# A change to a kernel

A Trainium2 kernel in raw Bass. Each change is traced through the code before it is run; then its result is given, and at the end why.

## The inputs

From the reference program:

~~~python
D_MODEL = 1024
BATCH = 1
SEQ = 512
DEPTH = 2
N_MEM = 256
HEAD_DIM = 64
ROPE_DIM = HEAD_DIM // 4
ROPE_THETA = 500000.0
RMS_EPS = 1e-6
N_TOK_HEADS = 12
N_MEM_HEADS = 4
MIX_WIDTH = (N_TOK_HEADS + N_MEM_HEADS) * HEAD_DIM
MEM_Q = N_MEM_HEADS * HEAD_DIM
D_FF = ((8 * D_MODEL // 3 + 255) // 256) * 256
Q_BLOCK = 128
DSA_KV_RANK = 128
DSA_NOPE = HEAD_DIM - ROPE_DIM
IDX_HEADS = 8
IDX_DIM = 64
DSA_TOPK_MAX = 256
DSA_COLS = [N_TOK_HEADS * HEAD_DIM, DSA_KV_RANK, ROPE_DIM,
            IDX_HEADS * IDX_DIM, IDX_DIM, IDX_HEADS, MEM_Q]
NSA_GROUPS = 2
NSA_HPG = N_TOK_HEADS // NSA_GROUPS
CMP_LEN = 32
CMP_STRIDE = 16
CMP_HIDDEN = 128
SLC_LEN = 64
SLC_TOP_MAX = 16
WIN = 512
NSA_Q_BLOCK = 64
FORCE_SCORE = 1e9
NSA_KV = NSA_GROUPS * HEAD_DIM
NSA_COLS = [N_TOK_HEADS * HEAD_DIM, NSA_KV, NSA_KV, NSA_KV, NSA_KV, NSA_KV, NSA_KV,
            N_TOK_HEADS * 3, MEM_Q]
N_A = (DEPTH + 1) // 2
N_B = DEPTH // 2
N_MIXERS = 2
N_GLA_LAYERS = (DEPTH + 1) // 2
def setup_inputs(seed=0):
    out = dict(first_inputs(seed))
    for name, value in second_inputs(seed + 1).items():
        if name != "x":
            out[name + "_2"] = value
    return out
def setup_inputs(seed=0):
    import zlib
    import numpy as np
    out = dict(_drawn_inputs(seed))
    spreads = {}
    factors = {'mem_norm': 8.0,
     'dsa_ckv_norm': 4.453,
     'nsa_cmp_pos_k': 64.0,
     'gla_b_gate_up_2': 8.0,
     'swa_sinks_2': 8.0,
     'ffn_norm': 3.913,
     'nsa_cmp_pos_v': 5.606,
     'nsa_cmp_k_w1': 4.038,
     'nsa_cmp_k_w2': 3.84}
    for name, (base, spread) in spreads.items():
        noise = np.random.default_rng([zlib.crc32(name.encode()), seed]).standard_normal(out[name].shape)
        drawn = base * np.exp(spread * noise) if base else spread * noise
        out[name] = __import__('jax').numpy.asarray(drawn.astype(out[name].dtype))
    for name, factor in factors.items():
        out[name] = (out[name] * factor).astype(out[name].dtype)
    return out
~~~

## The kernel

This version passes the check below. Parts that the changes do not touch are left out, as marked.

~~~python
from contextlib import ExitStack
import numpy as np
import concourse.bass as bass
from concourse import mybir
F32 = mybir.dt.float32
F32R = mybir.dt.float32r
BF16 = mybir.dt.bfloat16
I32 = mybir.dt.int32
ALU = mybir.AluOpType
ACT = mybir.ActivationFunctionType
AX = mybir.AxisListType
P = 128
SEQ, D, N_MEM, DEPTH = 512, 1024, 256, 2
KT = D // P
# ... lines 15 to 17 left out
RANK, IDX_HEADS, IDX_DIM, TOPK = 128, 8, 64, 128
# ... lines 19 to 23 left out
GLA_HEADS, GLA_CHUNK = 4, 64
N_CHUNK = SEQ // GLA_CHUNK
# ... lines 26 to 33 left out
GAINS = ["attn0", "attn1", "ffn0", "ffn1", "final", "mem0", "mem1", "mixpre0", "mixpre1", "mixpost0",
# ... lines 35 to 44 left out
def plan():
# ... lines 46 to 76 left out
    return [j for job in jobs for j in ([job, (inverse_of(job[0]), 0)] if job[0].startswith("sum.") and
                                        "mlppre" not in job[0] else [job])]
# ... lines 79 to 81 left out
for _n, (_name, _c) in enumerate(JOBS):
# ... lines 83 to 89 left out
for _late in ["inv.ffn0", "inv.attn1", "inv.ffn1", "inv.mixpre0", "inv.x"] + [f"goinv{h}" for h in range(4)]:
    INVERSES.insert(INVERSES.index("inv.mixpost0"), _late)
INVERSES.insert(INVERSES.index("inv.mixpost1"), "inv.mixpre1")
# ... lines 93 to 98 stand in the diff
FIRST = {
         "mlppre0": "mup00.0", "mixpre1": "sk", "mlppre1": "mup10.0"}
SUMS = ["attn0", "mem", "ffn0", "attn1", "ffn1", "final", "mixpost0", "mlppre0", "mlppost0",
        "mixpre1", "mixpost1", "mlppre1", "mlppost1"]
SUMMED = ["mixpost0", "mlppost0", "mixpost1", "mlppost1"]
UNITS = [("dsa", 48), ("mem0", 16), ("nsa0", 54), ("nsa1", 54), ("mem1", 16), ("swa0", 32), ("swa1", 32)]
UNIT0 = {n: sum(c for _, c in UNITS[:k]) for k, (n, _) in enumerate(UNITS)}
STAGED = {"dsa": 0, "mem0": 12, "nsa0": 16, "nsa1": 22, "mem1": 28, "swa0": 32, "swa1": 40}
# ... lines 107 to 125 left out
def attention_stream(eng, passes, begin, pair_of_heads):
    for n, (kind, pairs, pair) in enumerate(passes):
        per = PER_PAIR[kind]
        follow = passes[n + 1] if n + 1 < len(passes) else None
# ... lines 130 to 147 left out
def program(nc, A):
    with ExitStack() as ctx:
        def sb(name, shape, dt=F32, where=ctx):
            return where.enter_context(nc.sbuf_tensor(name, shape, dt))
        def sem(name):
            return ctx.enter_context(nc.semaphore(name))
# ... lines 154 to 245 left out
        with ExitStack() as s:
            sq_q = sb("sq_q", [P, KT, SEQ], where=s)
            sk = sb("sk", [P, SEQ], where=s)
# ... lines 249 to 256 left out
        with ExitStack() as s:
            m = sb("m", [P, KT, SEQ], where=s)
            with ExitStack() as s2:
                gained = sb("gained", [P, KT // 2, SEQ], where=s2)
# ... lines 261 to 264 left out
        h_hi = sb("h_hi", [P, KT, SEQ], F32R)
        h_lo = sb("h_lo", [P, KT, SEQ], F32R)
        tmp = sb("tmp", [P, 2, SEQ])
        sq = sb("sq", [P, 2, SEQ])
        sqacc = sb("sqacc", [P, SEQ])
# ... lines 270 to 274 left out
        ident = sb("ident", [P, P])
# ... lines 276 to 303 left out
        bank = [ctx.enter_context(nc.psum_tensor(f"bank{b}", [P, SEQ], F32)) for b in range(8)]
        score_bank, probT_bank, o_bank = bank[2:4] + bank[0:2], bank[4:6], bank[6:8]
# ... lines 306 to 309 left out
        def index_bank(n):
            return bank[2 + n % 6]
        late_sum_bank, late_inverse_bank = bank[6], bank[7]
        rstd_late = spare
        x_root_bank, gate_bank = bank[5], bank[2:5] + bank[6:7]
        def concat_of(n):
            return (cat_hi, cat_lo) if n < 2 else (h_hi, h_lo)
# ... lines 317 to 322 stand in the diff
        raw_loaded = [sem(f"raw_loaded{b}") for b in range(RAW)]
        hi_ready, lo_ready = sem("hi_ready"), sem("lo_ready")
# ... lines 325 to 333 left out
        gate_normed, silu_done, up_normed = sem("gate_normed"), sem("silu_done"), sem("up_normed")
        gain_made = sem("gain_made")
# ... lines 336 to 342 stand in the diff
        dsa_masked = sem("dsa_masked")
        q_staged, pos0_staged = sem("q_staged"), sem("pos0_staged")
# ... lines 345 to 365 left out
        def col(name, k=0):
            n = GAINS.index(name) * KT + k if name in GAINS else len(GAINS) * KT + EXTRA.index(name)
            return cols[:, n:n + 1]
# ... lines 369 to 377 left out
        def of(name):
            return bank[JOB[name] % 2]
# ... lines 380 to 447 left out
        def _(pool):
            def rest(t, per=0, i=0):
                pool.wait_ge(hi_ready, t + 1 + per * i)
                nc.gpsimd.tensor_tensor(w_lo[:, t % RING, :], w_raw[:, t % RAW, :],
                                        w_hi[:, t % RING, :].bitcast(F32), ALU.subtract).then_inc(lo_ready, 1)
# ... lines 453 to 463 left out
            def stage(hh, kind, pair, u, i):
                rows = slice(HD * hh, HD * hh + HD)
                before = STAGED[kind] + 2 * pair + hh + 2 * i
                if not isinstance(before, int) or before:
                    pool.wait_ge(q_staged, before)
                if kind.startswith("mem"):
                    wait_evacuated(pool, f"q{kind}.{pair}")
                    source, rstd = (qmem0, rstd_dsa) if kind == "mem0" else (qmem1, rstd_nsa)
                    nc.gpsimd.tensor_tensor(q_plain[rows, :], source[rows, pair, :], rstd[rows, :], ALU.mult).then_inc(q_staged, 1)
# ... lines 473 to 483 left out
            def add_sink(kind, pair, u, i):
                head, four = heads_before(kind, u), slice(slot_of(kind, u), slot_of(kind, u) + TT)
                pool.wait_ge(sink_ready, head + 1 + 2 * i)
                nc.gpsimd.tensor_tensor(oscale[:, four], psum_p[:, four], sinkexp[:, four], ALU.add).then_inc(sum_ready, 1)
            def pair_of_heads(per, at):
                for hh in range(2):
                    half = range(hh * per // 2, (hh + 1) * per // 2)
                    if at(0)[0].startswith("swa"):
                        add_sink(*at(half[0]))
                    if at(per):
# ... lines 494 to 518 stand in the diff
                tile = score[qt - 1][:, :]
                nc.gpsimd.memset(tile[:, 0:qt * P], 0.0).then_inc(idx_chain, 1)
                nc.gpsimd.tensor_copy(tile[:, qt * P:n], masks[:, P:2 * P]).then_inc(idx_chain, 1)
                pool.wait_ge(idx_chain, 2 * (qt - 1))
                for h in range(IDX_HEADS):
# ... lines 524 to 529 left out
                    nc.gpsimd.tensor_tensor(tile, tile, weighed[c % 2][:, 0:n], ALU.add).then_inc(idx_added, 1)
# ... lines 531 to 536 left out
            for passes, after, first, heads, names in ((STREAMS[0], "wo0.0", 2, 12, []),
                                                (STREAMS[1], "wo1.0", 14, 24, ["mlppre0", "mixpre1"]),
# ... lines 539 to 544 left out
                    attention_begin(at)
                    rests(end - 1, end)
                    pool.wait_ge(q_split, heads)
# ... lines 548 to 554 stand in the diff
                if per or n >= 2:
                    pe.wait_ge(evacuated[n % 2], n // 2 + per // 2 * i)
            def chunk_ready(t, per=0, i=0):
                pe.wait_ge(lo_ready, t + 1 + per * i)
            def three(out, w, xs, first, last, swap=False):
                (wh, wl), (xh, xl) = w, xs
                for n, (a, b) in enumerate(((wh, xh), (wh, xl), (wl, xh))):
                    if swap:
# ... lines 563 to 577 stand in the diff
                for k in range(KT):
                    normed(norm, k)
                    r = nc.tensor.matmul(out, slot(t, k)[0], xs[1][:, k, :], start=False, stop=k == KT - 1)
# ... lines 581 to 587 stand in the diff
                for k in range(0 if norm else KT):
                    if cat == "gla":
                        pe.wait_ge(go_split, k + 1)
                    elif cat:
# ... lines 592 to 598 stand in the diff
                t = CHUNK[name]
                assert t % RING < RING - 1
                bank_free(JOB[name])
                chunk_ready(t + 1)
                for n, a in enumerate(tiles):
                    for k in range(KT):
                        w = [part[:, t % RING:t % RING + 2, k * P:(k + 1) * P] for part in (w_hi, w_lo)]
                        xs = (hs[0][:, k, a * P:(a + 1) * P], hs[1][:, k, a * P:(a + 1) * P])
                        out = of(name)[:, n * 2 * P:(n + 1) * 2 * P].rearrange("p (c n) -> p c n", c=2)
                        r = three(out, w, xs, k == 0, k == KT - 1, swap=True)
                r.then_inc(*((chunks_used, 2) if chunks else (small_done, 1)))
            def to_tokens(name, tile):
                job = f"{name}T"
                bank_free(JOB[job])
# ... lines 613 to 616 left out
                for a in range(TT):
                    r = nc.tensor.transpose(of(job)[:, a * P:(a + 1) * P], tile[:, a * P:(a + 1) * P], ident[:, :])
                r.then_inc(small_done, 1)
# ... lines 620 to 627 stand in the diff
                        r = nc.tensor.matmul(of(job)[:, a:a + 1], src[:, a * P:(a + 1) * P], ones[:, 0:1],
# ... lines 629 to 636 stand in the diff
                return r
            def inverse_roots(job, n=SEQ):
                job = inverse_of(job)
                bank_free(JOB[job])
                pe.wait_ge(inverse_ready, INVERSES.index(job) + 1)
                spread(of(job), inv_root, n // P).then_inc(small_done, 1)
# ... lines 643 to 651 stand in the diff
                    r = nc.tensor.matmul(late_sum_bank[:, a:a + 1], sum_tile(name)[:, a * P:(a + 1) * P], ones[:, 0:1], start=True, stop=True)
                r.then_inc(late_sum, 1)
# ... lines 654 to 656 left out
            def rope(name):
                job = f"rope.{name}"
                bank_free(JOB[job])
                wait_evacuated(pe, name)
                nc.tensor.matmul(of(job)[:, :], perm[:, :], rope_tile(name)[0], start=True, stop=True).then_inc(small_done, 1)
# ... lines 662 to 755 left out
            def concat(prefix, kind, units):
                o_tok = output_of(kind)
                pe.wait_ge(o_done, 2 + units)
                for j in range(KT):
                    name = f"{prefix}.{j}"
                    if j >= 2:
                        filler(2, bank[2])
                    bank_free(JOB[name])
                    for a in range(TT):
                        r = nc.tensor.transpose(of(name)[:, a * P:(a + 1) * P], o_tok[:, a, j * P:(j + 1) * P], ident[:, :])
                    r.then_inc(small_done, 1)
            def up(prefix, tiles, norm):
                n0, t0 = JOB[f"{prefix}.0"], CHUNK[f"{prefix}.0"]
                def products(u, i=0):
                    bank_free(n0 + u, 4, i)
                    chunk_ready(t0 + u, 4, i)
                    out = bank[(n0 + u) % 2][:, :]
                    for k in range(KT):
# ... lines 774 to 780 stand in the diff
                    for u in range(4):
                        products(u, i)
            def up_late(prefix, tiles, norm):
                n0, t0 = JOB[f"{prefix}.0"], CHUNK[f"{prefix}.0"]
                def tile(u, i=0):
                    bank_free(n0 + u, 4, i)
                    chunk_ready(t0 + u, 4, i)
                    return bank[(n0 + u) % 2][:, :]
                def products(out, u, ks):
                    for k in ks:
                        r = three(out, slot(t0 + u, k), (h_hi[:, k, :], h_lo[:, k, :]), k == 0, k == KT - 1)
                    return r
                after_norm(tile(0), t0, (h_hi, h_lo), norm).then_inc(chunks_used, 1)
                sum_late(norm)
# ... lines 795 to 803 left out
            def down(prefix, hi, lo, tiles, per_tile, step, before):
                n0, t0 = JOB[f"{prefix}.0"], CHUNK[f"{prefix}.0"]
                with pe.Fori(0, KT // step) as i:
                    for j in range(step):
                        bank_free(n0 + j, step, i)
                        for c in range(per_tile):
# ... lines 810 to 812 left out
                            for k in range(ks_):
                                f = c * KT + k
                                if j == 0:
                                    pe.wait_ge(act_ready, before + f + 1)
# ... lines 817 to 1002 left out
            def gla_states(h):
# ... lines 1004 to 1006 left out
                last = N_CHUNK - 1
                if h:
                    pe.wait_ge(state_made, last * h)
                for n in range(last):
                    o = GLA_CHUNK * (n % 2)
                    if n >= 5:
                        pe.wait_ge(state_made, last * h + n - 4)
# ... lines 1014 to 1033 left out
            for stage, h in GLA_STAGES:
                if stage == "gate" and h == 5:
                    around("gg5", {4: lambda: gla_states(3)})
                elif stage == "gate":
                    column_tile(f"gg{h}")
# ... lines 1039 to 1044 left out
                elif stage == "sum":
                    gla_sum(h)
                elif stage == "norm":
                    pe.wait_ge(inverse_ready, INVERSES.index(f"goinv{h}") + 1)
                    if h:
                        pe.wait_ge(group_normed, 2 * h)
# ... lines 1051 to 1057 stand in the diff
                    column_tile("sq0")
                    to_tokens("sv", diag)
                    for j in range(1, KT):
                        column_tile(f"sq{j}")
# ... lines 1062 to 1068 left out
                for j in range(KT):
                    column_tile(f"mix{l}.{j}", (h_hi, h_lo) if l else (gla_hi, gla_lo), cat=None if j else "scat" if l else "gla")
                sum_squares(f"mixpost{l}")
                for half in range(2):
                    up(f"mup{l}{half}", HALF_FT, None if half else f"mlppre{l}")
                    if half:
# ... lines 1075 to 1080 stand in the diff
            def split(t, per=0, i=0):
                act.wait_ge(raw_loaded[t % RAW], 16 * (t // RAW + 1) + 16 * per // RAW * i)
                if per or t >= RING:
                    act.wait_ge(chunks_used, t - RING + 1 + per * i)
                nc.scalar.activation(w_hi[:, t % RING, :], w_raw[:, t % RAW, :], ACT.Copy).then_inc(hi_ready, 1)
# ... lines 1086 to 1094 left out
            def move(name, out, src=None, func=ACT.Copy, **how):
                product(name)
                nc.scalar.activation(out, of(name)[:, 0:SEQ] if src is None else src, func, **how).then_inc(evacuated[JOB[name] % 2], 1)
            def square(k, name, src, n=SEQ, ready=None, later=0):
                b = 9 * SUMS.index(name)
# ... lines 1100 to 1102 left out
            def deviation(job, n=SEQ, scale=1.0):
                if job[4:] in ROOTED:
                    wait_evacuated(act, job)
                    nc.scalar.activation(root[:, :], inv_root[:, :], ACT.Sqrt).then_inc(root_ready, 1)
# ... lines 1107 to 1118 stand in the diff
                wait_product(act, name)
                nc.scalar.activation(out, of(name)[:, 0:SEQ] if src is None else src, ACT.Copy, **how).then_inc(evacuated[JOB[name] % 2], 1)
            def root_late(name, n=TT):
# ... lines 1122 to 1128 left out
            def index_logits(qt, between):
# ... lines 1130 to 1137 left out
                for h in range(IDX_HEADS):
# ... lines 1139 to 1146 left out
                    nc.scalar.activation(weighed[n % 2][:, 0:n_], relu_l[:, n % 2, 0:n_], ACT.Identity,
                                         scale=widx[:, qt, h:h + 1]).then_inc(idx_weighed, 1)
            def round_queries(kind, j, tile):
                for part, hi, _ in both_heads(kind, j, tile):
                    nc.scalar.activation(hi, part, ACT.Copy).then_inc(q_rounded, 1)
            def round_keys(raw, hi):
                for part, _, to, _ in both_groups(raw, hi):
                    nc.scalar.activation(to, part, ACT.Copy).then_inc(k_rounded, 1)
            def exponentials(kind, pair, u, i):
# ... lines 1156 to 1164 left out
                nc.scalar.activation(prob[:, g % 2, 0:n], score_bank[bank_of(kind, u)][:, 0:n], ACT.Exp, bias=nmax[:, s4:s4 + 1],
                                     scale=1.0 if kind.startswith("mem") else -1.0, accum_out=psum_p[:, s4:s4 + 1]).then_inc(probs_ready, 1)
# ... lines 1167 to 1170 left out
            def move_transposed(kind, pair, u, i):
# ... lines 1172 to 1176 left out
                nc.scalar.activation(probT[:, g % 2, 0:n], probT_bank[g % 2][:, 0:n], ACT.Copy).then_inc(probT_ready[g % 2], 1)
# ... lines 1178 to 1189 left out
            def concat(prefix, n):
                hi, _ = concat_of(n)
                for j in range(KT):
                    name = f"{prefix}.{j}"
                    product(name)
                    nc.scalar.activation(hi[:, j, :], of(name)[:, :], ACT.Copy).then_inc(cat_rounded, 1)
            def loop(t0, steps, per, body):
# ... lines 1197 to 1201 left out
                if over:
                    last = steps - 1
# ... lines 1204 to 1228 left out
            def down(prefix, per_tile, step, name, src):
                t0, n0 = CHUNK[f"{prefix}.0"], JOB[f"{prefix}.0"]
                def body(i, ahead):
                    for j in range(step):
# ... lines 1233 to 1237 left out
                        if name in ("attn1", "final"):
                            scale = gains_at(name, j + step * i) if name == "attn1" else both_gains[:, bass.ds(j + step * i, 1)]
                            nc.scalar.activation(h_hi[:, bass.ds(step * i + j, 1), :].rearrange("p a n -> p (a n)"), tile, ACT.Identity,
                                                 scale=scale).then_inc(gain_rounded, 1)
                        nc.scalar.activation(sq[:, j % 2, :], tile, ACT.Square).then_inc(sq_done, 1)
                        if name == "final":
                            act.wait_ge(gained_sq_added, j + 1 + step * i)
                            nc.scalar.activation(tmp[:, j % 2, :], tile, ACT.Square,
                                                 scale=cols[:, bass.ds(GAINS.index("final") * KT + j + step * i, 1)]).then_inc(gained_sq_done, 1)
# ... lines 1247 to 1302 left out
            move_now("widxT", widx[:, :, :], of("widxT")[:, :].rearrange("p (a n) -> p a n", a=TT)[:, :, 96:96 + IDX_HEADS],
                     scale=IDX_HEADS ** -0.5 * IDX_DIM ** -0.5)
# ... lines 1305 to 1344 left out
            for l in range(DEPTH):
                if l == 1:
# ... lines 1347 to 1387 left out
                    def values(name, first):
                        product(name)
                        for n in range(2):
                            r = nc.scalar.activation(v_nsa[:, first + n, :], of(name)[:, n * 2 * P:(n + 1) * 2 * P], ACT.Identity,
                                                     scale=inv_root[:, first + n:first + n + 1])
# ... lines 1393 to 1422 left out
            def gate_exponentials(h):
# ... lines 1424 to 1426 left out
                nc.scalar.activation(g_ab[:, :], gate_bank[h][:, :], ACT.Abs, bias=col(f"gla_b{h}")).then_inc(g_absed, 1)
                act.wait_ge(g_absed, h + 1)
                nc.scalar.activation(g_ab[:, :], g_ab[:, :], ACT.Exp, scale=-1.0).then_inc(act_step, 1)
# ... lines 1430 to 1433 left out
                nc.scalar.activation(g_exp[:, :], g_cum[:, :], ACT.Exp, scale=1.0 / GATE_NORM).then_inc(g_exped, 1)
                nc.scalar.activation(g_inv[:, :], g_cum[:, :], ACT.Exp, scale=-1.0 / GATE_NORM).then_inc(g_exped, 1)
                act.wait_ge(g_diffed, h + 1)
                nc.scalar.activation(g_end[:, :], g_end[:, :], ACT.Exp, scale=1.0 / GATE_NORM).then_inc(g_exped, 1)
            def gla_values(h, part):
                name, first = f"gv{h}.{part}", 2 * (part == "b")
                product(name)
                for n in range(2):
                    r = nc.scalar.activation(gv[:, first + n, 2 * h * P:(2 * h + 2) * P], of(name)[:, n * 2 * P:(n + 1) * 2 * P], ACT.Identity,
                                             scale=mean_sq[:, first + n:first + n + 1])
# ... lines 1444 to 1455 left out
            for stage, h in GLA_STAGES:
# ... lines 1457 to 1463 left out
                elif stage == "outputs":
                    for j in range(2):
# ... lines 1466 to 1469 left out
                        nc.scalar.activation(g_o[j][:, h, :], of(name)[:, :], ACT.Copy).then_inc(act_step, 1)
# ... lines 1471 to 1473 left out
                elif stage == "split":
                    wait_product(act, "go3.1")
                    for j in range(2):
                        act.wait_ge(go_made, 2 * h + j + 1)
                        nc.scalar.activation(gla_hi[:, 2 * h + j, :], gsilu[:, 2 * h + j, :], ACT.Copy).then_inc(go_rounded, 1)
            for l in range(DEPTH):
# ... lines 1480 to 1498 left out
                for j in range(KT):
                    split_ahead(CHUNK[f"mix{l}.{j}"])
# ... lines 1501 to 1518 stand in the diff
        def _(dve):
            steps = [0]
# ... lines 1521 to 1526 left out
            def add_square(k, name, n=SEQ, per=0, i=0):
                b = SUMS.index(name)
# ... lines 1529 to 1531 left out
                nc.vector.tensor_tensor(acc, acc, square_of(name, k, n), ALU.add).then_inc(sq_added, 1)
            def roots_on_diagonal(job, n=SEQ):
                a = n // P
                if job[4:] in ROOTED:
                    wait_product(dve, job)
                    nc.vector.tensor_tensor(inv_root[:, :], of(job)[:, 0:TT], eps_out[:, :], ALU.add).then_inc(evacuated[JOB[job] % 2], 1)
                    dve.wait_ge(root_ready, ROOTED.index(job[4:]) + 1)
                wait_evacuated(dve, job)
# ... lines 1540 to 1549 left out
            def inverse(job, n=SEQ):
                roots_on_diagonal(job, n)
                wait_product(dve, inverse_of(job))
                return of(inverse_of(job))[:, 0:n]
            def release(job):
                dve.sem_inc(evacuated[JOB[inverse_of(job)] % 2], 1)
            def rope(name, tables=(rope_c, rope_s)):
# ... lines 1557 to 1562 left out
                if name in TURNED:
                    dve.wait_ge(turned, TURNED.index(name) + 1)
                    step(nc.vector.tensor_tensor(turned_bank(name)[:, :], turned_bank(name)[:, :], tables[1][:, :], ALU.mult))
                    nc.vector.tensor_tensor(out, t[:, 0, :], turned_bank(name)[:, :], ALU.add).then_inc(roped, 1)
                    return
                else:
                    job = f"rope.{name}"
                    wait_product(dve, job)
                    nc.vector.tensor_tensor(t[:, 1, :], of(job)[:, :], tables[1][:, :], ALU.mult).then_inc(evacuated[JOB[job] % 2], 1)
                    dve.wait_ge(dve_step, steps[0])
                    wait_evacuated(dve, job)
                nc.vector.tensor_tensor(out, t[:, 0, :], t[:, 1, :], ALU.add).then_inc(roped, 1)
# ... lines 1575 to 1586 left out
            def rest_of_queries(kind, j, tile):
                dve.wait_ge(q_rounded, 2 * (split_queries(kind)[2] + j) + 2)
                for part, hi, lo in both_heads(kind, j, tile):
                    nc.vector.tensor_tensor(lo, part, hi.bitcast(F32), ALU.subtract).then_inc(q_split, 1)
            def rest_of_keys(n, raw, hi, lo):
                dve.wait_ge(k_rounded, n + 1)
                nc.vector.tensor_tensor(lo, raw, hi.bitcast(F32), ALU.subtract).then_inc(k_split, 1)
            def rest_of_both(before, raw, hi, lo):
                dve.wait_ge(k_rounded, before + 4)
                for part, rounded, _, (to, g) in both_groups(raw, hi):
                    nc.vector.tensor_tensor(lo[to, g, :], part, rounded.bitcast(F32), ALU.subtract).then_inc(k_split, 1)
            def masked_minimum(src, mask, least, s4):
                dve.sem_inc(masking, 1)
                nc.vector.tensor_tensor_reduce(src, src, mask, -1.0, least, ALU.add, ALU.min, nmax[:, s4:s4 + 1]).then_inc(max_ready, 1)
# ... lines 1601 to 1758 left out
            def down(prefix, per_tile, step_, name, dst, add):
# ... lines 1760 to 1763 left out
                with dve.Fori(0, KT // step_) as i:
                    for j in range(step_):
# ... lines 1766 to 1770 left out
                        if name in ("attn1", "final"):
                            follow = "attn1" if name == "attn1" else "mixpre0"
                            scale = gains_at(name, j + step_ * i) if name == "attn1" else both_gains[:, bass.ds(j + step_ * i, 1)]
# ... lines 1774 to 1926 left out
            def gla_gate(h):
# ... lines 1928 to 1939 left out
                last = cum[:, :, GLA_CHUNK - 1:GLA_CHUNK].to_broadcast([P, N_CHUNK, GLA_CHUNK])
# ... lines 1941 to 1970 left out
            def gla_norm(h):
                dve.wait_ge(group_spread, h + 1)
                for j in range(2):
                    nc.vector.scalar_tensor_tensor(tmp[:, j, :], g_o[j][:, h, :], col(f"gla_n{j}"), group_root_bank[:, :], ALU.mult, ALU.mult).then_inc(
                        group_normed, 1)
                for j in range(2):
                    dve.wait_ge(group_normed, 2 * h + j + 1)
                    dve.wait_ge(g_silu, 2 * h + j + 1)
                    nc.vector.tensor_tensor(gsilu[:, 2 * h + j, :], tmp[:, j, :], gsilu[:, 2 * h + j, :], ALU.mult).then_inc(go_made, 1)
# ... lines 1980 to 1983 left out
            def gla_split(h):
                for j in range(2):
                    k = 2 * h + j
                    dve.wait_ge(go_rounded, k + 1)
                    nc.vector.tensor_tensor(gla_lo[:, k, :], gsilu[:, k, :], gla_hi[:, k, :].bitcast(F32), ALU.subtract).then_inc(go_split, 1)
# ... lines 1989 to 2001 left out
            for l in range(DEPTH):
                if l == 1:
# ... lines 2004 to 2007 left out
                    def projected(name, n, out, bias, *scale):
# ... lines 2009 to 2011 left out
                        nc.vector.tensor_scalar(out, out, bias, *(scale or [None]), *([ALU.add] + [ALU.mult] * len(scale))).then_inc(swa_biased, 1)
# ... lines 2013 to 2026 left out
                for j in range(KT):
# ... lines 2028 to 2031 left out
                    else:
                        ins = nc.vector.tensor_scalar(m[:, j, :], of(name)[:, :], col("swa_b_out", j), None, ALU.add)
                    ins.then_inc(evacuated[JOB[name] % 2], 1)
                    add_square(j, f"mixpost{l}")
                def add_normed(name):
                    follow = FOLLOWED.get(name)
# ... lines 2038 to 2063 stand in the diff
                    if half:
                        wait_product(dve, f"sum.mlppre{l}")
                        nc.vector.tensor_scalar(mean_sq[:, :], of(f"sum.mlppre{l}")[:, 0:TT], EPS, None, ALU.add).then_inc(
                            evacuated[JOB[f"sum.mlppre{l}"] % 2], 1)
                        wait_evacuated(dve, f"sum.mlppre{l}")
                        step(nc.vector.scalar_tensor_tensor(eps_out[:, :], mean_sq[:, :], EPS, mean_sq[:, :], ALU.mult, ALU.mult))
                    down(f"mdown{l}{half}", 2, 2, f"mlppost{l}" if half else f"mlppre{l}", m, half == 1)
                add_normed(f"mlppost{l}")
# ... lines 2072 to 2183 left out
~~~

## The check

Each version is built for the chip and then run in the instruction-level simulator with its race detector on. The run must end, and the outputs must be finite and agree with the reference within bounds. A version can fail by a data race, a semaphore race, a deadlock, NaN or inf, wrong values, a read of memory that it has not written, or a refusal by the build. The simulator fills memory that was never written with NaN and refuses most reads of bytes that still belong to an earlier tile. The race detector takes semaphore waits and drains, with what follows from them, as order. Queue order serves between TensorE's matmuls and transposes, except in the row-tile case below; on another engine it does not order a compute instruction's write after an earlier compute instruction's read, whatever the distance. It also counts as data races, when nothing orders them, two engines on one PSUM bank and 32-partition quadrant, reads included; two matmuls from different row tiles of one tiling mode into one bank and quadrant; and two Pool instructions in which different Q7 cores both read or both write the same 16 partitions, the cores being counted from each operand's start partition. A wait on an engine's compute instruction covers its earlier compute instructions. Most reads of SBUF or PSUM bytes last written under another tensor's name are refused, padding included.

## Change 1, to the kernel above

~~~diff
--- before.py
+++ after.py
@@ -93,6 +93,8 @@
 GAINED = ["attn0", "ffn0", "attn1", "ffn1", "mixpre0", "mlppre0", "mixpre1", "mlppre1"]
 AFTER_ADD = ["mlppre0", "mixpre1", "mlppre1"]
 FOLLOWED = {"mixpost0": "mlppre0", "mlppost0": "mixpre1", "mixpost1": "mlppre1"}
+POST_ORDER = [4, 5, 0, 1, 6, 7, 2, 3]
+BY_PE = KT // 2
 ROOTED = ["attn0", "mem", "ffn0", "attn1", "ffn1", "mixpre0", "mlppost0", "mixpre1", "mlppost1"]
 LATE = ["attn0", "mem", "ffn0", "attn1", "ffn1", "mixpre0", "mixpre1"]
 SPREAD = ["attn0", "ffn0", "attn1", "ffn1", "mixpre0", "x", "mixpre1"]
@@ -317,6 +319,10 @@
         def state_bank(n):
             return bank[2 + n % 5][:, 0:2 * P]
         group_root_bank = bank[7]
+        def x_bank(k):
+            return bank[2 + k][:, :]
+        def scaled_bank(k):
+            return bank[6 + k % 2][:, :]
         consts_in, mem_in, x_in = sem("consts_in"), sem("mem_in"), [sem(f"x_in{k}") for k in range(KT)]
         cols_in = sem("cols_in")
         cmp_in, gla_in = sem("cmp_in"), sem("gla_in")
@@ -336,7 +342,8 @@
         gain_rounded, gain_split = sem("gain_rounded"), [sem("gain_split_even"), sem("gain_split_odd")]
         gained_sq_done, gained_sq_added = sem("gained_sq_done"), sem("gained_sq_added")
         x_normed, m_scaled = sem("x_normed"), sem("m_scaled")
-        x_added = [sem("x_added_even"), sem("x_added_odd")]
+        x_added, x_summed, x_moved = sem("x_added"), sem("x_summed"), sem("x_moved")
+        post_split = [sem("post_split_vector"), sem("post_split_gpsimd")]
         ckv_normed, roped = sem("ckv_normed"), sem("roped")
         idx_ready, idx_relu, idx_weighed = sem("idx_ready"), sem("idx_relu"), sem("idx_weighed")
         idx_added, idx_chain, idx_summed = sem("idx_added"), sem("idx_chain"), sem("idx_summed")
@@ -494,25 +501,16 @@
                         kind, pair, u, i = at(half[-1])
                         pool.wait_ge(scores_ready, UNIT0[kind] + pair * per + u + 1 + per * i)
                         stage(hh, *at(per))
-            def add_normed(name):
-                b = SUMMED.index(name)
-                def rest_of_gained(k):
-                    pool.wait_ge(gain_made, KT // 2 * AFTER_ADD.index(FOLLOWED[name]) + k // 2 + 1)
-                    nc.gpsimd.tensor_tensor(h_lo[:, k, :], gained[:, k // 2, :], h_hi[:, k, :].bitcast(F32), ALU.subtract).then_inc(gain_split[1], 1)
-                for k in range(1, KT, 2):
-                    pool.wait_ge(m_scaled, KT * b + k + 1)
-                    nc.gpsimd.tensor_tensor(x[:, k, :], x[:, k, :], tmp[:, k % 2, :], ALU.add).then_inc(x_added[1], 1)
-                    if name in FOLLOWED and k >= 3:
-                        rest_of_gained(k - 2)
-                if name in FOLLOWED:
-                    rest_of_gained(KT - 1)
+            def rests_behind(name):
+                for k in range(BY_PE, KT):
+                    pool.wait_ge(gain_made, BY_PE * AFTER_ADD.index(name) + k - BY_PE + 1)
+                    nc.gpsimd.tensor_tensor(h_lo[:, k, :], gained[:, k - BY_PE, :], h_hi[:, k, :].bitcast(F32), ALU.subtract).then_inc(post_split[1], 1)
             def norms(start, names):
                 for name in names:
                     end = CHUNK[FIRST[name]] + AHEAD
                     rests(start, end)
                     start = end
-                    if name in SUMS[1:] and SUMS[SUMS.index(name) - 1] in SUMMED:
-                        add_normed(SUMS[SUMS.index(name) - 1])
+                    rests_behind(name)
                 return start
             def index_scores(qt, between):
                 n = (qt + 1) * P
@@ -548,7 +546,6 @@
                 attention_stream(pool, passes, first_pair_then_all, pair_of_heads)
                 start = norms(start, names)
             rests(start, N_CHUNKS)
-            add_normed("mlppost1")
         @block.tensor
         def _(pe):
             def bank_free(n, per=0, i=0):
@@ -563,15 +560,35 @@
                         a, b = b, a
                     r = nc.tensor.matmul(out, a, b, start=first and n == 0, stop=last and n == 2)
                 return r
-            POST_FILL = {0: 16, 1: 2, 2: 10, 4: 10, 6: 10}
             def filler(n, out):
                 for _ in range(n):
                     nc.tensor.matmul(out[:, 0:3 * P], ident_b[:, :], masks_b[:, :], start=True, stop=True)
-            def after_norm(out, t, xs, norm, fill={}):
+            def after_post(out, t, norm):
+                post = SUMMED[AFTER_ADD.index(norm)]
+                filler(9, out)
+                for n, k in enumerate(POST_ORDER):
+                    wh, wl = slot(t, k)
+                    if n in (2, 6):
+                        for a in POST_ORDER[n:n + 2]:
+                            add_scaled(post, a)
+                    rounded(norm, POST_ORDER.index(k))
+                    nc.tensor.matmul(out, wh, h_hi[:, k, :], start=n == 0, stop=False)
+                    nc.tensor.matmul(out, wl, h_hi[:, k, :], start=False, stop=False)
+                for k in (*range(BY_PE, KT), *range(BY_PE)):
+                    by = int(k >= BY_PE)
+                    pe.wait_ge(post_split[by], BY_PE * AFTER_ADD.index(norm) + k % BY_PE + 1)
+                    r = nc.tensor.matmul(out, slot(t, k)[0], h_lo[:, k, :], start=False, stop=k == BY_PE - 1)
+                return r
+            def begin_sum(post, k):
+                b = SUMMED.index(post)
+                pe.wait_ge(*((x_moved, BY_PE * b) if b else (x_normed, KT)))
+                nc.tensor.matmul(x_bank(k), ident[:, :], x[:, k, :], start=True, stop=False)
+            def add_scaled(post, k):
+                pe.wait_ge(m_scaled, KT * SUMMED.index(post) + POST_ORDER.index(k) + 1)
+                nc.tensor.matmul(x_bank(k), ident[:, :], tmp[:, k % 2, :], start=False, stop=True).then_inc(x_summed, 1)
+            def after_norm(out, t, xs, norm):
                 for k in range(KT):
                     wh, wl = slot(t, k)
-                    if k in fill:
-                        filler(fill[k], bank[4])
                     rounded(norm, k)
                     nc.tensor.matmul(out, wh, xs[0][:, k, :], start=k == 0, stop=False)
                     nc.tensor.matmul(out, wl, xs[0][:, k, :], start=False, stop=False)
@@ -581,7 +598,7 @@
                 return r
             def slot(t, k, width=P):
                 return (w_hi[:, t % RING, k * P:k * P + width], w_lo[:, t % RING, k * P:k * P + width])
-            def column_tile(name, hs=(h_hi, h_lo), n=SEQ, last=True, norm=None, cat=None, fill={}):
+            def column_tile(name, hs=(h_hi, h_lo), n=SEQ, last=True, norm=None, cat=None):
                 t = CHUNK[name]
                 bank_free(JOB[name])
                 chunk_ready(t)
@@ -592,7 +609,7 @@
                         wait_evacuated(pe, f"{cat}.{k}")
                     r = three(of(name)[:, 0:n], slot(t, k), (hs[0][:, k, :], hs[1][:, k, :]), k == 0, last and k == KT - 1)
                 if norm:
-                    r = after_norm(of(name)[:, 0:n], t, hs, norm, fill)
+                    r = after_post(of(name)[:, :], t, norm) if norm in AFTER_ADD else after_norm(of(name)[:, 0:n], t, hs, norm)
                 if last:
                     r.then_inc(chunks_used, 1)
             def token_tiles(name, chunks, tiles, hs=(h_hi, h_lo)):
@@ -620,8 +637,9 @@
             def rounded(name, k):
                 pe.wait_ge(gain_rounded, KT * GAINED.index(name) + k + 1)
             def normed(name, k):
-                pe.wait_ge(gain_split[k % 2], KT // 2 * GAINED.index(name) + k // 2 + 1)
-            def sum_of(job, sources, n=SEQ, inverse=True, fill=0):
+                before = sum(n not in AFTER_ADD for n in GAINED[:GAINED.index(name)])
+                pe.wait_ge(gain_split[k % 2], KT // 2 * before + k // 2 + 1)
+            def sum_of(job, sources, n=SEQ, inverse=True):
                 bank_free(JOB[job])
                 for a in range(n // P):
                     for c, src in enumerate(sources):
@@ -629,8 +647,9 @@
                                              start=c == 0, stop=c == len(sources) - 1)
                 r.then_inc(small_done, 1)
                 if inverse:
-                    filler(fill, bank[4])
+                    begin_sum(job[4:], 2)
                     inverse_roots(job, n)
+                    begin_sum(job[4:], 3)
             def spread(out, by_token, tiles=TT):
                 for a in range(tiles):
                     r = nc.tensor.matmul(out[:, a * P:(a + 1) * P], by_token[:, a:a + 1].to_broadcast([P, P]), ident[:, :], start=True, stop=True)
@@ -643,9 +662,11 @@
             def sum_squares(name, n=SEQ):
                 post = name in SUMMED
                 if post:
-                    filler(11, bank[4])
+                    for k in range(2):
+                        begin_sum(name, k)
+                    filler(2, x_bank(2))
                 pe.wait_ge(sq_added, 9 * SUMS.index(name) + 9)
-                sum_of(f"sum.{name}", [sqacc], n, post, 3)
+                sum_of(f"sum.{name}", [sqacc], n, post)
             def sum_late(name, tiles=TT):
                 pe.wait_ge(sq_added, 9 * (SUMS.index(name) + 1))
                 for a in range(tiles):
@@ -774,7 +795,7 @@
                         r = three(out, slot(t0 + u, k), (h_hi[:, k, :], h_lo[:, k, :]), k == 0, k == KT - 1)
                     r.then_inc(chunks_used, 1)
                 if norm:
-                    column_tile(f"{prefix}.0", norm=norm, fill=POST_FILL)
+                    column_tile(f"{prefix}.0", norm=norm)
                     for u in range(1, 4):
                         products(u)
                 with pe.Fori(1 if norm else 0, tiles // 4) as i:
@@ -1051,7 +1072,7 @@
                     spread(group_root_bank, inv_root).then_inc(group_spread, 1)
             for l in range(DEPTH):
                 if l == 1:
-                    column_tile("sk", norm="mixpre1", fill=POST_FILL)
+                    column_tile("sk", norm="mixpre1")
                     column_tile("sv")
                     sum_late("mixpre1")
                     inverse_late("mixpre1")
@@ -1075,6 +1096,8 @@
                         sum_squares(f"mlppre{l}")
                     down(f"mdown{l}{half}", mact_hi, mact_lo, HALF_FT, 2, 2, 2 * FT + HALF_FT * (2 * l + half))
                 sum_squares(f"mlppost{l}")
+            for k in range(BY_PE):
+                add_scaled("mlppost1", k)
         @block.scalar
         def _(act):
             following = [0]
@@ -1107,12 +1130,25 @@
                     return
                 product(job)
                 nc.scalar.activation(root[:, 0:n // P], of(job)[:, 0:n // P], ACT.Sqrt, scale=scale, bias=eps[:, 0:1]).then_inc(evacuated[JOB[job] % 2], 1)
-            def round_gained(name, added):
-                for k in range(KT):
-                    act.wait_ge(x_added[k % 2], added + k // 2 + 1)
-                    nc.scalar.activation(h_hi[:, k, :], x[:, k, :], ACT.Identity, scale=col(name, k)).then_inc(gain_rounded, 1)
-                    if k % 2:
-                        nc.scalar.activation(gained[:, k // 2, :], x[:, k, :], ACT.Identity, scale=col(name, k)).then_inc(gain_made, 1)
+            def round_gained(name):
+                b = AFTER_ADD.index(name)
+                def rounded(k):
+                    act.wait_ge(*((x_summed, BY_PE * b + k + 1) if k < BY_PE else (x_added, BY_PE * b + k - BY_PE + 1)))
+                    nc.scalar.activation(h_hi[:, k, :], x_bank(k) if k < BY_PE else x[:, k, :], ACT.Identity, scale=col(name, k)).then_inc(gain_rounded, 1)
+                def gain(k):
+                    nc.scalar.activation(gained[:, k - BY_PE, :], x[:, k, :], ACT.Identity, scale=col(name, k)).then_inc(gain_made, 1)
+                for n in (0, 4):
+                    for k in POST_ORDER[n:n + 2]:
+                        rounded(k)
+                    for k in POST_ORDER[n:n + 2]:
+                        gain(k)
+                    for k in POST_ORDER[n + 2:n + 4]:
+                        rounded(k)
+                for k in range(BY_PE):
+                    move_x(k)
+                act.wait_ge(x_moved, BY_PE * (b + 1))
+            def move_x(k):
+                nc.scalar.activation(x[:, k, :], x_bank(k), ACT.Copy).then_inc(x_moved, 1)
             def call(func):
                 nc.scalar.activation(nmax[:, 8:9], eps[:, 0:1], func)
             def move_now(name, out, src=None, **how):
@@ -1501,18 +1537,24 @@
                     wait_evacuated(act, f"mix{l}.{j}")
                     square(j, f"mixpost{l}", m[:, j, :])
                 deviation(f"sum.mixpost{l}")
-                round_gained(f"mlppre{l}", KT * l)
+                round_gained(f"mlppre{l}")
                 for half in range(2):
                     up_relu(l, half)
                     down(f"mdown{l}{half}", 2, 2, *((f"mlppost{l}", m) if half else (f"mlppre{l}", x)))
                 deviation(f"sum.mlppost{l}")
                 if l == 0:
-                    round_gained("mixpre1", KT // 2)
+                    round_gained("mixpre1")
                     for k in range(KT):
                         square(k, "mixpre1", x[:, k, :])
                 else:
-                    for k in range(KT):
-                        act.wait_ge(x_added[k % 2], KT * l + KT // 2 + k // 2 + 1)
+                    b = SUMMED.index("mlppost1")
+                    for k in POST_ORDER:
+                        if k < BY_PE:
+                            act.wait_ge(x_summed, BY_PE * b + k + 1)
+                            move_x(k)
+                            act.wait_ge(x_moved, BY_PE * b + k + 1)
+                        else:
+                            act.wait_ge(x_added, BY_PE * b + k - BY_PE + 1)
                         act.dma_start(A["out"][k], x[:, k, :]).then_inc(stored, 16)
             act.wait_ge(stored, 16 * KT)
         @block.vector
@@ -2038,26 +2080,28 @@
                     rstd = inverse(f"sum.{name}")
                     b = SUMMED.index(name)
                     def scaled(k):
-                        if b or k >= 2:
-                            dve.wait_ge(x_added[k % 2], KT // 2 * b + k // 2)
-                        nc.vector.scalar_tensor_tensor(tmp[:, k % 2, :], m[:, k, :], col(name, k), rstd, ALU.mult, ALU.mult).then_inc(m_scaled, 1)
-                    def rest_of_gained(k):
-                        dve.wait_ge(gain_rounded, KT * GAINED.index(follow) + k + 1)
-                        nc.vector.scalar_tensor_tensor(h_lo[:, k, :], x[:, k, :], col(follow, k), h_hi[:, k, :].bitcast(F32),
-                                                       ALU.mult, ALU.subtract).then_inc(gain_split[0], 1)
-                    scaled(0)
-                    for k in range(0, KT, 2):
-                        scaled(k + 1)
-                        dve.wait_ge(m_scaled, KT * b + k + 1)
-                        nc.vector.tensor_tensor(x[:, k, :], x[:, k, :], tmp[:, 0, :], ALU.add).then_inc(x_added[0], 1)
-                        if k + 2 < KT:
-                            scaled(k + 2)
-                        if follow and k:
-                            rest_of_gained(k - 2)
+                        if k < BY_PE and (b or k >= 2):
+                            dve.wait_ge(x_summed, BY_PE * b + max(k - 1, 0))
+                        if k >= BY_PE and (b or k >= 6):
+                            dve.wait_ge(x_added, BY_PE * b + max(k - 5, 0))
+                        to = tmp[:, k % 2, :] if k < BY_PE else scaled_bank(k)
+                        nc.vector.scalar_tensor_tensor(to, m[:, k, :], col(name, k), rstd, ALU.mult, ALU.mult).then_inc(m_scaled, 1)
+                    def added(k):
+                        dve.wait_ge(m_scaled, KT * b + POST_ORDER.index(k) + 1)
+                        nc.vector.tensor_tensor(x[:, k, :], x[:, k, :], scaled_bank(k), ALU.add).then_inc(x_added, 1)
+                    for n in (0, 4):
+                        for k in POST_ORDER[n:n + 2]:
+                            scaled(k)
+                        for k in POST_ORDER[n:n + 2]:
+                            added(k)
+                        for k in POST_ORDER[n + 2:n + 4]:
+                            scaled(k)
                     dve.wait_ge(m_scaled, KT * (b + 1))
                     release(f"sum.{name}")
-                    if follow:
-                        rest_of_gained(KT - 2)
+                    for k in range(BY_PE if follow else 0):
+                        dve.wait_ge(gain_rounded, KT * GAINED.index(follow) + POST_ORDER.index(k) + 1)
+                        nc.vector.scalar_tensor_tensor(h_lo[:, k, :], x_bank(k), col(follow, k), h_hi[:, k, :].bitcast(F32),
+                                                       ALU.mult, ALU.subtract).then_inc(post_split[0], 1)
                 add_normed(f"mixpost{l}")
                 for half in range(2):
                     up_relu(l, half)
~~~

### Trace

1. The diff, in order.
- Constants: `POST_ORDER = [4, 5, 0, 1, 6, 7, 2, 3]` and `BY_PE = 4`.
- Banks: `x_bank(k)` is bank 2+k, called for k = 0..3 (banks 2 to 5). `scaled_bank(k)` is bank 6 + k % 2.
- Semaphores: `x_added` becomes one semaphore; `x_summed`, `x_moved` and the pair `post_split` are new.
- Pool: `add_normed` is replaced by `rests_behind`, which makes `h_lo` for k = 4..7; the last `add_normed("mlppost1")` call goes.
- PE: `after_post`, `begin_sum` and `add_scaled` are new. The fills move, `normed` counts differently, and `add_scaled` runs four times at the end.
- ACT: `round_gained` is rewritten, `move_x` copies banks 2 to 5 into `x`, and the output stores follow `POST_ORDER`.
- DVE: `add_normed` is rewritten. It writes `tmp` for k < 4 and banks 6 and 7 for k ≥ 4, and reads `x_bank(k)` for the remainders.

2. Names and operand legality. `begin_sum` and `add_scaled` use `ident` and `x` or `tmp`, all F32 in SBUF, with a 512-column F32 output, which is one bank. `scaled` writes F32 into PSUM from DVE, which is a 4-byte write. `added` has one PSUM input, `scaled_bank(k)`, and one SBUF input. The remainder has one PSUM tensor, `x_bank(k)`, and `h_hi` from SBUF. `scaled` reads `rstd` from PSUM and `m` from SBUF. No instruction takes two tensors from PSUM, and Pool touches only `gained`, `h_hi` and `h_lo`, all SBUF.

3. Could the accumulation group in a bank be broken? `begin_sum(k)` has `start=True, stop=False`, and `add_scaled(k)` has `start=False, stop=True`. Each k owns its bank. `filler(2, x_bank(2))` writes bank 4 before `begin_sum(job[4:], 2)` starts that bank afresh. `filler(9, out)` writes the product's own bank before `start=n == 0`. The groups stay whole.

4. Does the PE/DVE/ACT chain stall? Take b = 0.
- DVE runs scaled(4), scaled(5), added(4), added(5) (`x_added` 2), then scaled(0), scaled(1) (`m_scaled` 4).
- ACT's rounded(4) and rounded(5) need `x_added` 1 and 2, giving `gain_rounded` base+2. PE passes n = 0 and 1, and at n = 2 `add_scaled(0)` and `add_scaled(1)` need `m_scaled` 3 and 4, giving `x_summed` 2.
- scaled(6) needs `x_added` 1, scaled(7) needs 2; added(6) and added(7) bring it to 4. scaled(2) needs `x_summed` 1, scaled(3) needs 2. PE at n = 6 needs `m_scaled` 7 and 8.
The first round completes. For b = 1, scaled(0) needs `x_summed` 4 and scaled(4) needs `x_added` 4, both reached in b = 0. At b = 3 the trailing loop performs `add_scaled` 0 to 3 with no dependency on ACT.

5. Reuse of `tmp` and banks 6 and 7. scaled(2) overwrites `tmp` half 0 after `x_summed` 4b+1, PE's read for k = 0; scaled(3) waits 4b+2. scaled(6) overwrites bank 6 after `x_added` 4b+1, added(4)'s read. These close on `dve.wait_ge(x_summed, BY_PE * b + max(k - 1, 0))` and its `x_added` companion.

6. Changed counts. `normed` subtracts the `AFTER_ADD` norms, which no longer increment `gain_split`; for "mixpre0" it gives 4 names, 4 × 4 increments per parity. `post_split` takes 4 increments per norm on each side, matching `BY_PE * AFTER_ADD.index(norm) + k % BY_PE + 1`. `gain_made` takes k = 4, 5, 6, 7 in order under `POST_ORDER`, agreeing with `k - BY_PE + 1`.

7. Who reads banks 2 to 5 after the sum? ACT first: `rounded(k)` reads `x_bank(k)` after `x_summed`. Later on ACT:
`for k in range(BY_PE): move_x(k)`, where `move_x` is `nc.scalar.activation(x[:, k, :], x_bank(k), ACT.Copy).then_inc(x_moved, 1)`.
DVE also reads them: `dve.wait_ge(gain_rounded, KT * GAINED.index(follow) + POST_ORDER.index(k) + 1)` and then `scalar_tensor_tensor(h_lo[:, k, :], x_bank(k), ...)`. Is ACT's second read of a bank ordered against DVE's read?

8. By hand for mlppre0, whose index in `GAINED` is 5, so the base is 40. For k = 0 DVE waits `gain_rounded` 43, increment of ACT's rounded(0). That orders DVE's read of bank 2 after rounded(0) only. ACT then issues rounded(1), gains, rounded(2), rounded(3), and `move_x(0)`, which has no wait. The last ACT wait before it is `x_summed` 4 for rounded(3), satisfied by PE's `add_scaled(3)`, which depends on DVE's `m_scaled` 8, issued before any remainder. Nothing orders DVE's remainder on bank 2 before `move_x(0)`.

9. The other direction: does DVE wait for `x_moved`? Its wait is on `gain_rounded`, at most 48 (k = 3, position 7), which rounded(3) raises before `move_x(0)` is issued. No `x_moved` wait stands in `add_normed`. For k = 3, DVE reads bank 5 after 48 while ACT performs `move_x(0)` to `move_x(3)`, the last on bank 5 too. ACT's only own wait, `act.wait_ge(x_moved, BY_PE * (b + 1))`, comes after the copies. The pair is unordered for all four banks, over all partitions.

10. Both accesses are reads, yet that does not excuse them. The Trainium skill's page on PSUM states that a ScalarE read with a VectorE read on one bank and quadrant raises `PSUM_COLLISION`, and the check counts reads between two engines. All four quadrants of banks 2 to 5 are affected.

11. Remaining places. The next `begin_sum` waits `x_moved`, and PE has also waited `post_split` for DVE's reads, so reuse by `begin_sum` is ordered. At `mlppost1` there is no `follow`, so DVE makes no remainder read and `move_x` is alone there.

12. Weighing: waits are reachable, counts agree and values would be right. The fault is the unordered pair of `move_x(k)` on ACT and the `h_lo` remainder on DVE, first met at mixpost0 with mlppre0, and absent of order on every schedule. The forecast is a data race in the form of a PSUM bank conflict.

Verdict before the run: it fails with a data race (chance of passing: 6 in 100).

### Result

The version failed with a data race.

~~~text
PsumBankConflict: PSUM bank conflict (core 0): Activation READ(bank2) and the earlier DVE READ(bank2) both use PSUM bank 2, partitions 0-31, and nothing orders them: the earlier instruction is DVE instruction #1520 and engine Activation is only synchronized with DVE instructions through #1519.
Prior Instruction I-15932 : DVE TensorScalarPtr wait:S[gain_rounded]>=43 out=[dt.float32r@h_lo_set:[[4096, 128], [1, 512]]] in=[dt.float32@bank2_set:[[512, 128], [1, 512]], dt.float32@cols_set+88:[[145, 128], [1, 1]], dt.float32@h_hi_set:[[4096, 128], [1, 512]]] op0=AluOpType.mult reverse0=False op1=AluOpType.subtract reverse1=False apply_transpose=False is_tensor_scalar_addr=False is_scalar_tensor_tensor=True is_tensor_tensor_scan=False negate_second_output=False  update:S[post_split_vector]++1
Current Instruction I-11560 : ACT Activation out=[dt.float32@x_set:[[4096, 128], [1, 512]]] in=[dt.float32@bank2_set:[[512, 128], [1, 512]], 0, 1, 0] func=ActivationFunctionType.Copy  update:S[x_moved]++1
~~~

## Trying a fix

Steps 8 and 9 found this: the DVE read of `bank2` at `gain_rounded` 43 is DVE #1520, the Activation read is `move_x(0)`, and ACT is synchronized only through #1519. Each `move_x(k)` needs its own bank's `post_split[0]` increment; `mlppost1` has no remainder, so needs none.

~~~diff
--- before.py
+++ after.py
@@ -1146,4 +1146,5 @@
                         rounded(k)
                 for k in range(BY_PE):
+                    act.wait_ge(post_split[0], BY_PE * b + k + 1)
                     move_x(k)
                 act.wait_ge(x_moved, BY_PE * (b + 1))
~~~

DVE raises `post_split[0]` four times per followed norm, k from 0 to 3, so `BY_PE * b + k + 1` is exactly the remainder on bank 2+k. No deadlock arises: the remainders need at most `gain_rounded` 48 for mlppre0, raised before the first copy, and never `x_moved`. The risk left is a later conflict that the first stop hid, around reuse of banks 2 to 7 in the second layer, where many lines are left out. Chance of passing: 83 in 100.

The patched version passed the check.

The pass confirms the order that the cause asked for, in the simulator only (the patched version was not run on a chip). It cures the fault: each copy waits for the remainder on its own bank. The bank needs one order or the other, not this one: a DVE wait on `x_moved` before each remainder would order the pair too. For the later norms the remainders do rest on the `x_moved` counts of the norm before, through `begin_sum`; no cycle follows. The patch gives up the chance for a copy, and for what ACT issues behind it, to run beside or ahead of that remainder; PE's sums in PSUM stay. The second-layer conflict that the forecast feared did not appear.

## Why change 1 failed

The deciding rule is in the message and on the Trainium skill's PSUM page: two engines on one bank and 32-partition quadrant need an order, reads included. Before the change both engines read `x` in SBUF, where two reads need none. On a chip, that page measured `PSUM_COLLISION` and wrong data for overlapping ScalarE and VectorE reads, so a run could be harmed (this kernel: not run on a chip).

The trace in hindsight. The forecast was right, by the real cause, and steps 8 and 9 decided it.

Step 8, "ACT then issues rounded(1), gains, rounded(2), rounded(3)", is incomplete: after `rounded(1)` come `rounded(6)` and `rounded(7)`, with `x_added` waits of 3 and 4, then the gains for 6 and 7. Those adds precede the remainders, so the finding stands.

Step 4, "with no dependency on ACT", is false: for mlppost1 `begin_sum` waits `x_moved` 12, raised by ACT, and the scaling needs `root_ready` from ACT. No cycle follows.

The patched version's pass with one added wait settles, for the simulator, the doubts closed in steps 3 to 6 and 11. No second fault was named.

To carry over. When an SBUF operand read by two engines moves into a PSUM bank, order every two accesses by different engines to one 32-partition quadrant of that bank, reads included, and count an engine's later second read as well.
